# A change to a kernel

A Trainium2 kernel in raw Bass. Each change is traced through the code before it is run; then its result is given, and at the end why.

## The inputs

From the reference program:

~~~python
D_MODEL = 1024
BATCH = 1
SEQ = 512
DEPTH = 1
N_MEM = 256
CONV_CH = D_MODEL
CONV_WIDTH = 31
N_HEADS = 8
HEAD_DIM = D_MODEL // N_HEADS
ATTN_W = N_HEADS * HEAD_DIM
IDX_HEADS = 8
IDX_DIM = 64
TOPK_MAX = 256
Q_BLOCK = 128
X_HEADS = 4
X_HEAD_DIM = 128
X_W = X_HEADS * X_HEAD_DIM
D_FF = 4 * D_MODEL
EPS = 1e-6
IN_SIZES = (CONV_CH, CONV_CH, ATTN_W, ATTN_W, ATTN_W, IDX_HEADS * IDX_DIM, IDX_DIM, IDX_HEADS, D_MODEL, D_MODEL)
IN_WIDTH = sum(IN_SIZES)
ML_HEADS = 4
ML_QK = 64
ML_V = 128
ML_CONV = 4
ML_CHUNK = 64
MLA_HEADS = 8
MLA_NOPE = 64
MLA_ROPE = 32
MLA_V = 64
MLA_Q_RANK = 256
MLA_KV_RANK = 128
ROPE_THETA = 10000.0
D_FF_2 = 4 * D_MODEL
ML_WIDTH = ML_HEADS * ML_V
MLA_WIDTH = MLA_HEADS * MLA_V
MIX_WIDTH = ML_WIDTH + MLA_WIDTH
QK_COLS = 2 * ML_HEADS * ML_QK
GATE_COLS = 2 * ML_HEADS
IN_WIDTH_2 = QK_COLS + 2 * ML_WIDTH + GATE_COLS + MLA_Q_RANK + MLA_KV_RANK + MLA_ROPE
_drawn_inputs = setup_inputs
def setup_inputs(seed=0):
    out = dict(first_inputs(seed))
    for name, value in second_inputs(seed + 1).items():
        if name != "x":
            out[name + "_2"] = value
    return out
def setup_inputs(seed=0):
    import zlib
    import numpy as np
    out = dict(_drawn_inputs(seed))
    spreads = {}
    factors = {'norm_mix_g': 3.359,
     'b_gate': 8.0,
     'conv_ln_g': 5.128,
     'conv_ln_b': 5.342,
     'norm_x_g': 8.0,
     'norm_mem_g': 8.0,
     'conv_b_2': 15.195,
     'q_norm_2': 7.379,
     'kv_norm_2': 2.695,
     'norm_ffn_g': 4.187,
     'ml_head_norm_2': 7.511}
    for name, (base, spread) in spreads.items():
        noise = np.random.default_rng([zlib.crc32(name.encode()), seed]).standard_normal(out[name].shape)
        drawn = base * np.exp(spread * noise) if base else spread * noise
        out[name] = jnp.asarray(drawn.astype(out[name].dtype))
    for name, factor in factors.items():
        out[name] = (out[name] * factor).astype(out[name].dtype)
    return out
~~~

## The kernel

This version passes the check below. Parts that the changes do not touch are left out, as marked.

~~~python
from contextlib import ExitStack
import numpy as np
import concourse.bass as bass
from concourse import mybir
ALU = mybir.AluOpType
ACT = mybir.ActivationFunctionType
AX = mybir.AxisListType
F32 = mybir.dt.float32
F32R = mybir.dt.float32r
I32 = mybir.dt.int32
P = 128
D = 1024
KB = D // P
T = 512
TB = T // P
M = 256
MB = M // P
EPS = 1e-6
TAPS = 31
# ... lines 20 to 24 left out
XH = 4
# ... lines 26 to 29 left out
MLA_HEADS = 8
NOPE = 64
ROPE = 32
MLA_V = 64
# ... lines 34 to 39 stand in the diff
TAKEN_BELOW = -3.2e38
STAGES = [("MK", 4), ("MV", 4), ("QI", 4), ("KI", 1), ("C", 16), ("G", 16), ("V", 8), ("ATT", 16),
          ("CO", 8), ("AO", 8), ("MX", 8), ("QX", 4), ("OX", 4), ("FF1", 64), ("CQ", 2), ("CKV", 1),
          ("KR", 1), ("QK", 4), ("VM", 4), ("OM", 4), ("UQ", 2), ("UKV", 1), ("WO", 8), ("FF2", 64)]
CH = {}
_n = 0
for _name, _count in STAGES:
    CH[_name] = _n
    _n += _count
CHUNKS = _n
OUTS = [("MK", 4), ("MV", 2), ("QI", 4), ("KI", 1), ("C", 16), ("G", 16), ("V", 8), ("ATT", 16),
        ("CO", 8), ("AO", 8), ("MX", 8), ("QX", 4), ("OX", 8), ("FF1", 64), ("CQ", 2), ("CKV", 1),
        ("KR", 1), ("QK", 4), ("VM", 4), ("OM", 4), ("UQ", 8), ("UKV", 8), ("WO", 8), ("FF2", 64)]
O = {}
_n = 0
for _name, _count in OUTS:
    O[_name] = _n
    _n += _count
DVE_FROM = O["CO"]
# ... lines 59 to 69 left out
CONSTS = [("ident", P), ("ones", P), ("bias", T), ("maskT", P), ("misc", 8)]
# ... lines 71 to 87 left out
ln_sum logits_ready mean2 mem_added mem_scaled mem_squared mix_added mix_hi mix_ready ml_conv ml_decay
ml_den ml_diag ml_floor ml_gated ml_hi ml_inv ml_mrow ml_num ml_out ml_ready ml_root ml_rows ml_s ml_sT
ml_scale ml_spread ml_sq ml_sum ml_var norm2 o_gated o_hi o_ready ox_first pT_copied pT_ready p_inv
p_ready p_scaled pad_zeroed post_added post_first post_scaled post_summed pv_done q_moved q_roped qi_split qk_pad
# ... lines 92 to 98 stand in the diff
ML_END = ML_EVERY * (ML_HEADS - 1) - ML_LEAD + 13
LN_MEAN_AT, LN_VAR_AT, LN_SCALE_AT, LN_SILU_AT, LN_SPLIT_AT = 4, 9, 12, 16, 17
MEM_SCALE_AT = 26
def program(nc, stream, xT, memT, cols_in, consts_in, sel_in, pos_in, out):
    with ExitStack() as ctx:
# ... lines 104 to 123 left out
        values = at("values", [P, TB, D], H0)
# ... lines 125 to 127 left out
        ssq = at("ssq", [P, T], QK0 + 2048)
        sq = at("sq", [P, 2, T], QK0 + 4096)
        bias = at("bias", [P, TB, T], BIAS0)
        kxT = at("kxT", [P, XH, M], KX0)
        vx = at("vx", [P, MB, XH * P], KX0 + 4096)
# ... lines 133 to 198 left out
        mixed = at("mixed", [P, KB, T], C0)
# ... lines 200 to 206 left out
        ones = con("ones", P)
        eps = con("misc", 1, EPS_COL)
        ps = [ctx.enter_context(nc.psum_tensor(f"bank{i}", [P, 512], F32)) for i in range(8)]
        STAT = 4
# ... lines 211 to 213 left out
        chunk_done = sem("chunk_done")
        evac_act = sem("evac_act")
        evac_dve = sem("evac_dve")
# ... lines 217 to 221 left out
        sems = {n: sem(n) for n in SEMAPHORES.split()}
# ... lines 223 to 248 left out
        def _(sp):
# ... lines 250 to 254 left out
            with sp.Fori(1, CHUNKS // RING) as i:
                for j in range(RING):
                    sp.wait_ge(chunk_done, RING * i + j - (RING - 1))
# ... lines 258 to 260 left out
            for i in range(KB):
                if i in POOL_ADDS:
                    sp.wait_ge(sems["y_pool"], POOL_ADDS.index(i) + 1)
                else:
                    sp.wait_ge(sems["y_written"], len([j for j in range(i + 1) if j not in POOL_ADDS]))
# ... lines 266 to 268 left out
        def _(pool):
# ... lines 270 to 274 left out
            last = CH["FF2"] // RING
# ... lines 276 to 282 left out
            for j in range(KB):
                nc.gpsimd.tensor_tensor(res[:, j, :], res[:, j, :], col("norm_final_g", j).to_broadcast([P, T]),
                                        ALU.mult).then_inc(sems["x2_gained"], 1)
            for j in range(KB):
                pool.wait_ge(sems["x2_gained"], j + 1)
                nc.gpsimd.tensor_tensor(res[:, j, :], res[:, j, :], rstd[:, :], ALU.mult).then_inc(sems["x2_done"], 1)
# ... lines 289 to 298 left out
            for j in range(1, KB):
                pool.wait_ge(sems["post_scaled"], j + 1)
                pool.wait_ge(sems["x2_done"], KB)
# ... lines 302 to 307 left out
            for j in POOL_ADDS:
                pool.wait_ge(sems["y_scaled"], j + 1)
                nc.gpsimd.tensor_tensor(y_out[:, j, :], ffy[:, j, :], res[:, j, :], ALU.add
                                        ).then_inc(sems["y_pool"], 1)
        @block.tensor
        def _(pe):
            def mm(o, l, r, start=True, stop=True):
                return nc.tensor.matmul(o, l, r, start=start, stop=stop)
            def three(o, wh, wl, xh, xl, start, stop):
                mm(o, wh, xh, start, False)
                mm(o, wh, xl, False, False)
                return mm(o, wl, xh, False, stop)
            def bank_free(o, first=None):
                if (o if first is None else first) >= DVE_FROM + RING:
                    pe.wait_ge(evac_dve, o - RING + 1 - DVE_FROM)
                elif first is not None or RING <= o <= DVE_FROM:
                    pe.wait_ge(evac_act, o - RING + 1)
            def chunk(c, slot, o, bank, hi, lo, width=T, ready=None, base=0, first=None, ks=range(KB)):
                if ks[0] == 0:
                    pe.wait_ge(w_lo_done, c + 1)
                    if o is not None:
                        bank_free(o, first)
                for k in ks:
                    if ready is not None:
                        pe.wait_ge(ready, base + k + 1)
                    m = three(ps[bank][:, 0:width], w_slot(w_hi, slot, k), w_slot(w_lo, slot, k),
                              hi[:, k, 0:width], lo[:, k, 0:width], k == 0, k == KB - 1)
                if ks[-1] == KB - 1:
                    m.then_inc(chunk_done, 1)
            def stage(name, n, hi, lo, width=T, ready=None, base=0):
                c0, o0 = CH[name], O[name]
                if n <= RING:
                    for j in range(n):
                        chunk(c0 + j, (c0 + j) % RING, o0 + j, (o0 + j) % RING, hi, lo, width,
                              ready if j == 0 else None, base)
                    return
                with pe.Fori(0, n // RING) as i:
                    for j in range(RING):
                        chunk(RING * i + c0 + j, (c0 + j) % RING, RING * i + (o0 + j), (o0 + j) % RING,
                              hi, lo, width, ready if j == 0 else None, base, first=o0 + j)
            def token_major(c0, o0, blocks, hi, lo, ready=None, base=0, beside=None):
                for t in range(RING):
                    slot = (c0 + t) % RING
                    if beside is not None:
                        beside(t)
                    pe.wait_ge(w_lo_done, c0 + t + 1)
                    for b in range(blocks):
                        if t == 0:
                            bank_free(o0 + b)
                        for kk in range(2):
                            k = 2 * t + kk
                            if ready is not None and b == 0:
                                pe.wait_ge(ready, base + k + 1)
                            o = ps[(o0 + b) % RING][:, :]
                            xh, xl = hi[:, k, b * P:(b + 1) * P], lo[:, k, b * P:(b + 1) * P]
                            wh, wl = w_slot(w_hi, slot, kk, T), w_slot(w_lo, slot, kk, T)
# ... lines 364 to 369 stand in the diff
                    if s is not None:
# ... lines 371 to 381 stand in the diff
                    for tb in range(TB):
                        m = mm(ps[5][:, tb * P:(tb + 1) * P], ones, spread[:, tb, :])
                    m.then_inc(sems["scales_ready"], 1)
            def attend(G0, n_heads, score, value, hook=None):
# ... lines 386 to 391 left out
                def turn(n):
# ... lines 393 to 396 left out
                    for kb in range(keys_of(G, qb) // P):
                        r = slice(kb * P, (kb + 1) * P)
                        m = nc.tensor.transpose(ps[6 + U % 2][:, r], probs[:, U % 2, r], ident)
                    m.then_inc(sems["pT_ready"], 1)
                def values_out(n):
# ... lines 402 to 406 left out
                    for kb in range(nk):
                        m = mm(out_of(G)[0][:, qb * P:(qb + 1) * P], value(G, kb),
# ... lines 409 to 412 left out
                for n in range(n_units):
                    if n + 2 < n_units:
                        scores(n + 2)
                    if hook is not None:
# ... lines 417 to 424 left out
            token_major(CH["MV"], O["MV"], MB, mem_hi, mem_lo,
                        beside=lambda t: token_scales((sems["squares_added"], KB - 1), x_sq[:, 0, :], 1, t - 1))
# ... lines 427 to 430 left out
            mm(ps[4][:, 0:M], ones, mem_sq[:, 0, :])
            for b in range(MB):
# ... lines 433 to 440 left out
            m.then_inc(sems["wi_turned"], 1)
            for n in range(3 * IDX_HEADS):
# ... lines 443 to 446 left out
                o, keys, b = ps[6 + n % 2][:, 0:(qb + 1) * P], slice(0, (qb + 1) * P), slice(qb * P, (qb + 1) * P)
# ... lines 448 to 450 left out
                mm(o, qi_parts[:, h, b], ki_hi[:, keys], True, False)
                mm(o, qi_parts[r, h, b], ki_lo[r, keys], False, True).then_inc(sems["logits_ready"], 1)
            stage("C", 16, a_hi, a_lo)
            stage("G", 16, a_hi, a_lo)
            for half in range(2):
                token_major(CH["V"] + 4 * half, O["V"] + 4 * half, TB, a_hi, a_lo)
# ... lines 457 to 461 left out
            def conv_out_chunk(j, ks=range(KB)):
                c = CH["CO"] + j
                if ks[0] == 0 and j < 2:
                    pe.wait_ge(evac_act, DVE_FROM)
                elif ks[0] == 0:
                    pe.wait_ge(evac_dve, j - 1)
                chunk(c, c % RING, None, j % 2, b_hi, b_lo, ready=sems["convact_ready"] if j == 0 else None, ks=ks)
            def dsa_score(G, qb, o):
                pe.wait_ge(evac_act, O["ATT"] + 2 * G + 2)
                return mm(o, qT[:, G % 2, qb * P:(qb + 1) * P], kT[:, G % 2, 0:(qb + 1) * P])
            def dsa_hook(n):
# ... lines 473 to 479 left out
                if n in (LN_MEAN_AT, LN_VAR_AT):
                    pe.wait_ge(sems["ln_added"], (KB - 1) * (1 if n == LN_MEAN_AT else 2))
                    mm(ps[3][:, :], ones, ln_rstd[:, :]).then_inc(sems["ln_sum"], 1)
# ... lines 483 to 485 left out
            attend(DSA_G, HEADS, dsa_score,
                   lambda G, kb: values[:, kb, G * P:(G + 1) * P], dsa_hook)
# ... lines 488 to 490 left out
            pe.wait_ge(evac_dve, KB)
            stage("AO", KB, c_hi, c_lo, ready=sems["o_ready"])
            stage("MX", KB, a_hi, a_lo, ready=sems["mix_ready"])
            def xq_chunk(h, ks=range(KB)):
                if ks[0] == 0:
                    last = O["QX"] + (h - RING if h < XH - 1 else 0)
                    pe.wait_ge(evac_dve, last + 1 - DVE_FROM)
# ... lines 498 to 509 stand in the diff
                if h == 0 and qb < 2:
                    pe.wait_ge(sems["stat_root"], 3)
                return mm(o, qxT[:, h, qb * P:(qb + 1) * P], kxT[:, h, :])
            attend(X_G, XH, x_score, lambda G, kb: vx[:, kb, (G - X_G) * P:(G - X_G + 1) * P], x_hook)
            for j in range(XH):
                c = CH["OX"] + j
                pe.wait_ge(w_lo_done, c + 1)
                for r in range(2):
                    o = O["OX"] + 2 * j + r
                    bank_free(o)
                    for k in range(XH):
                        if j == 0 and r == 0:
                            pe.wait_ge(sems["o_ready"], X_G + k + 1)
                        m = three(ps[o % RING][:, :], w_slot(w_hi, c % RING, r * XH + k),
                                  w_slot(w_lo, c % RING, r * XH + k), xo_hi[:, k, :], xo_lo[:, k, :],
                                  k == 0, k == XH - 1)
                    if r == 0:
                        m.then_inc(sems["ox_first"], 1)
                m.then_inc(chunk_done, 1)
# ... lines 529 to 542 left out
            def norm_ffn(k):
                if k == KB - 1:
                    stat(3, STAT, [(sems["ssq_added"], 2 * KB, ssq[:, :])])
            feed_forward("FF1", 0, 1, norm_ffn)
            stage("CQ", 2, a_hi, a_lo, ready=sems["hg_ready"], base=2 * KB)
            stat(4, STAT, [(sems["ssq_added"], 3 * KB, ssq[:, :])])
# ... lines 549 to 552 left out
            for tb in range(TB):
                m = nc.tensor.transpose(ps[6][:, tb * P:(tb + 1) * P], ssq[:, tb * P:(tb + 1) * P], ident)
            m.then_inc(sems["rt_turned"], 1)
            stage("QK", 4, a_hi, a_lo)
            stat(6, STAT, [(sems["cq_squared"], k + 1, cq_sq[:, k, :]) for k in range(2)])
# ... lines 558 to 560 left out
            for t in range(2):
                c = CH["UQ"] + t
                pe.wait_ge(w_lo_done, c + 1)
                for j in range(4):
# ... lines 565 to 572 left out
                    if j < 3:
                        m.then_inc(sems["uq_out"], 1)
                m.then_inc(chunk_done, 1)
# ... lines 576 to 584 left out
            for j in range(TB):
# ... lines 586 to 590 left out
                m.then_inc(chunk_done if j == TB - 1 else sems["kv_values_done"], 1)
# ... lines 592 to 598 left out
            pe.wait_ge(evac_dve, O["WO"] - DVE_FROM)
# ... lines 600 to 604 left out
            def ml_step(h, st):
# ... lines 606 to 619 left out
                if 4 <= st < 4 + TB:
# ... lines 621 to 626 left out
                    part = sT[:, u % 2, 0:T - jb * P]
                    mm(num[:, jb * P:T], v_ml[:, jb, h * ML_V:(h + 1) * ML_V], part, jb == 0, jb == TB - 1)
                    for qb in range(jb, TB):
                        m = mm(dn[:, qb:qb + 1], part[:, (qb - jb) * P:(qb - jb + 1) * P], ones[:, 0:1],
                               jb == 0 and qb == 0, jb == TB - 1)
                    m.then_inc(sems["ml_out"], 1)
                if st == 8:
                    pe.wait_ge(sems["ml_sq"], h + 1)
                    pe.wait_ge(sems["ml_den"], h + 1)
                    for tb in range(TB):
                        m = mm(dn[:, TB + tb:TB + tb + 1], ml_square[:, tb * P:(tb + 1) * P], ones[:, 0:1])
                    m.then_inc(sems["ml_sum"], 1)
                if st == 10:
                    pe.wait_ge(sems["ml_spread"], h + 1)
                    for tb in range(TB):
                        m = mm(dn[:, tb * P:(tb + 1) * P], ones, ml_spread[:, tb, :])
# ... lines 643 to 646 left out
            def mla_score(G, qb, o):
# ... lines 648 to 651 left out
                return mm(o, qh[0:NOPE + ROPE, h, qb * P:(qb + 1) * P], kh[0:NOPE + ROPE, h, 0:(qb + 1) * P])
# ... lines 653 to 658 left out
            for j in range(KB):
                c, o = CH["WO"] + j, O["WO"] + j
# ... lines 661 to 663 left out
                for k in order:
                    if j == 0 and k < ML_HEADS:
                        pe.wait_ge(sems["ml_ready"], k + 1)
                    elif j == 0:
                        pe.wait_ge(sems["o_ready"], MLA_G + 2 * (k - ML_HEADS) + 2)
# ... lines 669 to 681 stand in the diff
            rounded = [0]
            def round_chunk(c, slot, turn):
                act.wait_ge(raw_landed[slot], 16 * turn)
                if not isinstance(c, int) or c >= RING:
                    act.wait_ge(chunk_done, c - (RING - 1))
# ... lines 687 to 691 left out
                    rounded[0] += 1
            def root(n, dst, bank, scale, width=T, sums=None):
                if sums is None:
                    act.wait_ge(sems["stat_ready"], n + 1 if n < 9 else n)
# ... lines 696 to 703 stand in the diff
                def exps(n):
                    U, G, qb = 4 * G0 + n, G0 + n // 4, n % 4
                    act.wait_ge(sems["s_masked"], U + 1)
                    if U >= 2:
                        act.wait_ge(sems["pT_ready"], U - 1)
                    r = slice(0, keys_of(G, qb))
                    A.activation(probs[:, U % 2, r], ps[4 + U % 2][:, r], ACT.Exp, bias=negmax[:, U % 2:U % 2 + 1],
                                 scale=-1.0, accum_out=rowsum[:, U % 2:U % 2 + 1]).then_inc(sems["p_ready"], 1)
                def turned(n):
# ... lines 713 to 716 left out
                    r = slice(0, keys_of(G, qb))
# ... lines 718 to 724 left out
                for n in range(n_units):
                    if hook is not None:
# ... lines 727 to 732 left out
                    if after is not None:
# ... lines 734 to 747 left out
            for k in range(KB):
                A.activation(x_sq[:, k, :], res[:, k, :], ACT.Square).then_inc(sems["squares"], 1)
                if k == 1:
                    empty(CH["MK"], O["MK"], kxT[:, 0, :], width=M)
                    round_to(CH["MK"] + 1)
            for j in range(1, XH):
                empty(CH["MK"] + j, O["MK"] + j, kxT[:, j, :], width=M)
                if j == 2:
                    root(0, ncol[:, :], STAT, 1.0 / D, TB)
                round_to(CH["MK"] + j + 1)
            for k in range(KB):
                act.wait_ge(sems["start_scaled"], k + 1)
                A.copy(a_hi[:, k, :], res[:, k, :]).then_inc(sems["start_hi"], 1)
# ... lines 761 to 767 stand in the diff
                act.wait_ge(chunk_done, CH["QI"] + j + 1)
                bank = ps[(O["QI"] + j) % RING]
                A.copy(qi_parts[low, 2 * j, :], bank[low, :])
                A.copy(qi_parts[high, 2 * j + 1, :], bank[high, :]).then_inc(evac_act, 1)
            round_to(CH["KI"])
            act.wait_ge(chunk_done, CH["KI"] + 1)
# ... lines 774 to 786 left out
            root(1, mem_rstd[:, :], 4, 1.0 / D, M + MB)
            for j in range(16):
                c, o = CH["C"] + j, O["C"] + j
                round_to(c)
                act.wait_ge(chunk_done, c + 1)
# ... lines 792 to 795 left out
            for j in range(16):
                c, o = CH["G"] + j, O["G"] + j
                round_to(c)
                act.wait_ge(chunk_done, c + 1)
                gate = (gate_c if j < KB else gate_a)[:, j % KB, :]
                A.activation(gate, ps[o % RING][:, :], ACT.Sigmoid, bias=col("b_gate", j)).then_inc(evac_act, 1)
            for half in range(2):
# ... lines 803 to 809 stand in the diff
                act.wait_ge(chunk_done, c + 1)
                dst = (qT if n % 2 == 0 else kT)[:, (n // 2) % 2, :]
                A.copy(dst, ps[n % 2][:, :]).then_inc(evac_act, 1)
            def dsa_hook(n):
# ... lines 814 to 820 left out
                if LN_MEAN_AT < n <= LN_MEAN_AT + KB // 2:
                    for k in range(2 * (n - LN_MEAN_AT) - 2, 2 * (n - LN_MEAN_AT)):
                        act.wait_ge(sems["centred"], k + 1)
                        A.activation(ln_sq[:, k, :], conv_io[:, k, :], ACT.Square).then_inc(sems["ln_squared"], 1)
# ... lines 825 to 848 left out
            def residual(e, hset, i, gain, dst_hi, done, src=None, gain_g=None):
                src = res if src is None else src
                act.wait_ge(*done)
                if dst_hi is not None:
                    A.activation(dst_hi[:, i, :], src[:, i, :], ACT.Copy, scale=gain).then_inc(sems["hg_hi"], 1)
                if e == 4 and i >= 2:
                    act.wait_ge(sems["post_summed"], i - 1)
# ... lines 856 to 862 stand in the diff
                        act.wait_ge(sems["ssqg_added"], i)
                    A.activation(sq_g[:, :], src[:, i, :], ACT.Square, scale=gain_g).then_inc(sems["res_sqg"], 1)
            for j in range(KB):
                round_to(CH["MX"] + j)
                residual(0, 0, j, col("norm_x_g", j), b_hi, (evac_dve, O["MX"] + j + 1 - DVE_FROM))
            round_to(CH["QX"])
            root(2, rstd[:, :], STAT, 1.0 / D)
# ... lines 870 to 873 left out
            attend(X_G, XH, x_hook)
            for j in range(KB):
                round_to(CH["OX"] + j // 2)
                residual(1, 1, j, col("norm_ffn_g", j), a_hi, (evac_dve, O["OX"] + j + 1 - DVE_FROM))
            root(3, rstd[:, :], STAT, 1.0 / D)
            def ff_group(name, s, g, last=None, beside=None):
                c0, o0 = CH[name], O[name]
                for j in range(2 * KB):
                    if beside is not None:
# ... lines 883 to 889 left out
                    if j < KB:
                        f = g * KB + (32 * s + j)
                        act.wait_ge(evac_dve, g * 16 + (o0 + j + 1 - DVE_FROM))
# ... lines 893 to 895 left out
                        A.activation(ff_f[:, j % 2, :], ff_t[:, j % 2, :], ACT.Square).then_inc(sems["f_sq"], 1)
                        act.wait_ge(sems["f_sq"], f + 1)
                        A.copy(b_hi[:, j, :], ff_f[:, j % 2, :]).then_inc(sems["f_hi"], 1)
                    elif last is not None:
                        last(j - KB, g * 16 + (o0 + j))
            def feed_forward(name, s, last, beside=None):
# ... lines 902 to 905 left out
                ff_group(name, s, FF_GROUPS - 1, last)
# ... lines 907 to 909 left out
            rr = slice(NOPE, NOPE + ROPE)
# ... lines 911 to 922 left out
            A.activation(sq[:, 0, :], sq[:, 0, :], ACT.Sqrt, bias=eps).then_inc(sems["stat_root"], 1)
            round_to(CH["CKV"])
            for i in range(3):
                act.wait_ge(evac_dve, O["CQ"] + i + 1 - DVE_FROM)
                A.activation(cq_sq[:, i, :], cq[:, i, :], ACT.Square).then_inc(sems["cq_squared"], 1)
                round_to(CH["CQ"] + 1 + i)
            act.wait_ge(evac_dve, O["KR"] + 1 - DVE_FROM)
# ... lines 930 to 953 left out
            def open_gate(j):
                act.wait_ge(evac_dve, O["OM"] + j + 1 - DVE_FROM)
# ... lines 956 to 962 left out
            for t in range(2):
                c, o = CH["UQ"] + t, O["UQ"] + 4 * t
                round_to(c)
                act.wait_ge(sems["uq_out"], 3 * t + 3)
                A.copy(qh[0:NOPE, 4 * t + 1, :], ps[(o + 2) % RING][NOPE:2 * NOPE, :]).then_inc(sems["q_moved"], 1)
                act.wait_ge(chunk_done, c + 1)
# ... lines 969 to 980 left out
            def ml_step(h, st):
# ... lines 982 to 998 left out
                if st == 7:
# ... lines 1000 to 1002 left out
                    A.activation(ml_square[:, :], ps[0][:, :], ACT.Square).then_inc(sems["ml_sq"], 1)
# ... lines 1004 to 1014 left out
            for n in range(-ML_LEAD, 0):
                ml_hook(n)
            attend(MLA_G, MLA_HEADS, after=ml_hook)
            for n in range(4 * MLA_HEADS, ML_END):
# ... lines 1019 to 1025 stand in the diff
                         (sems["post_added"], j) if j else (sems["post_first"], 1))
            root(9, rstd[:, :], STAT, 1.0 / D, sums=(sems["post_summed"], KB))
            feed_forward("FF2", 1, lambda i, o: residual(
                5, None, i, None, None, (evac_dve, o + 1 - DVE_FROM), src=ffy))
            root(10, ncol[:, :], STAT, 1.0 / D, TB)
        @block.vector
        def _(dve):
# ... lines 1033 to 1039 left out
            def spread_columns(c, dst, done):
                for tb in range(TB):
                    m = V.tensor_scalar(dst[:, tb, :], ident, c[:, tb:tb + 1], None, ALU.mult)
                m.then_inc(done, 1)
            def token_scales(n, count):
                inverse(n, ncol[:, :])
                spread_columns(ncol, spread, sems["spread_done"])
                dve.wait_ge(sems["scales_ready"], count)
# ... lines 1048 to 1051 left out
            def attend(G0, n_heads, hook=None):
                n_units = 4 * n_heads
                def mask(n):
# ... lines 1055 to 1059 left out
                    r = slice(0, keys_of(G, qb))
# ... lines 1061 to 1094 left out
            for k in range(1, KB):
                dve.wait_ge(sems["squares"], k + 1)
# ... lines 1097 to 1127 left out
            dve.wait_ge(sems["wi_turned"], 1)
            V.tensor_copy(wiT[:, :, :], ps[5][:, 0:TB * IDX_HEADS].rearrange("p (t h) -> p t h", t=TB)
                          ).then_inc(sems["wi_copied"], 1)
            dve.wait_ge(sems["wi_copied"], 1)
# ... lines 1132 to 1164 left out
            with dve.Fori(0, KB // 2) as r:
# ... lines 1166 to 1171 left out
                for k in range(TAPS):
                    for e in range(2):
# ... lines 1174 to 1182 left out
                        last = k == TAPS - 1
                        V.scalar_tensor_tensor(out=blk(conv_io, e, 0, T) if last else acc, in0=u, scalar=w,
                                               in1=acc, op0=ALU.mult, op1=ALU.add
                                               ).then_inc(sems["conv_done"] if last else sems["tap_done"], 1)
            def gate_conv(j):
                dve.wait_ge(chunk_done, CH["CO"] + j + 1)
                V.tensor_tensor(gate_c[:, j, :], ps[j % 2][:, :], gate_c[:, j, :], ALU.mult).then_inc(evac_dve, 1)
            def dsa_hook(n):
# ... lines 1191 to 1199 left out
                if n == MEM_SCALE_AT + 2:
                    for b in range(MB):
                        V.tensor_scalar(vx[:, b, :], vx[:, b, :], mem_rstd[:, M + b:M + b + 1], None, ALU.mult
# ... lines 1203 to 1223 left out
                if n in (LN_VAR_AT + 1, LN_VAR_AT + 2):
                    dve.wait_ge(sems["ln_root"], 1)
                    half = ln_rstd[:, (n - LN_VAR_AT - 1) * (T // 2):(n - LN_VAR_AT) * (T // 2)]
                    V.reciprocal(half, half).then_inc(sems["ln_inv"], 1)
# ... lines 1228 to 1241 left out
            for j in range(KB):
                dve.wait_ge(chunk_done, CH["AO"] + j + 1)
                V.tensor_tensor(gate_a[:, j, :], ps[(O["AO"] + j) % RING][:, :], gate_a[:, j, :], ALU.mult
                                ).then_inc(evac_dve, 1)
                dve.wait_ge(evac_dve, O["AO"] + j + 1 - DVE_FROM)
                V.tensor_tensor(gate_c[:, j, :], gate_c[:, j, :], gate_a[:, j, :], ALU.add).then_inc(sems["mix_added"], 1)
                dve.wait_ge(sems["mix_hi"], j + 1)
# ... lines 1249 to 1255 stand in the diff
                else:
                    dve.wait_ge(sems["ssq_added"], n)
                    V.tensor_tensor(ssq[:, :], ssq[:, :], sq[:, i % 2, :], ALU.add).then_inc(sems["ssq_added"], 1)
# ... lines 1259 to 1263 left out
            def accumulate(o, t, i, own=True):
                if own:
                    dve.wait_ge(evac_dve, o - DVE_FROM)
                V.tensor_tensor(t[:, i, :], ps_of(o), t[:, i, :], ALU.add).then_inc(evac_dve, 1)
            dve.wait_ge(x_again, 16)
            for j in range(KB):
                dve.wait_ge(chunk_done, CH["MX"] + j + 1)
# ... lines 1271 to 1274 left out
            def x_queries(h):
                dve.wait_ge(chunk_done, CH["QX"] + h + 1)
                V.tensor_tensor(qxT[:, h, :], ps[(3, 0, 1, 3)[h]][:, :], rstd[:, :], ALU.mult).then_inc(evac_dve, 1)
            def x_hook(n):
                if n % 4 == 1 and n // 4 + 1 < XH:
                    x_queries(n // 4 + 1)
            x_queries(0)
            attend(X_G, XH, x_hook)
            for j in range(KB):
                if j % 2 == 0:
                    dve.wait_ge(sems["ox_first"], j // 2 + 1)
                else:
                    dve.wait_ge(chunk_done, CH["OX"] + j // 2 + 1)
# ... lines 1288 to 1291 left out
            def ff_group(name, s, g, dst, last=None, beside=None):
                c0, o0 = CH[name], O[name]
                for j in range(2 * KB):
                    if beside is not None:
                        beside(j)
                    dve.wait_ge(chunk_done, g * 16 + (c0 + j + 1))
                    o = g * 16 + (o0 + j)
                    bank = ps[(o0 + j) % RING][:, :]
                    if j < KB:
# ... lines 1301 to 1304 left out
                        V.scalar_tensor_tensor(out=ff_t[:, j % 2, :], in0=bank, scalar=0.0, in1=rstd[:, :],
                                               op0=ALU.max, op1=ALU.mult).then_inc(evac_dve, 1)
# ... lines 1307 to 1309 left out
                    else:
                        i = j - KB
                        if s == 1 and isinstance(g, int) and g == 0:
                            V.tensor_copy(dst[:, i, :], bank).then_inc(evac_dve, 1)
                        else:
                            dve.wait_ge(evac_dve, g * 16 + (o0 + j - DVE_FROM))
                            V.tensor_tensor(dst[:, i, :], bank, dst[:, i, :], ALU.add).then_inc(evac_dve, 1)
# ... lines 1317 to 1338 left out
            def rotary(j):
# ... lines 1340 to 1343 left out
                if KB < j < KB + 3:
                    dst, turn_off, off = ((sinT, 0.0, 0.0), (cosT, 0.25, float(np.pi / 2)))[j - KB - 1]
# ... lines 1346 to 1348 left out
                    src = ang
                    for i, part in enumerate((PI_HI, PI_MID, PI_LO)):
                        stepwise(V.scalar_tensor_tensor(out=dst, in0=kq, scalar=-part, in1=src, op0=ALU.mult,
                                                        op1=ALU.add), n + 3 + i)
                        src = dst
                    stepwise(V.tensor_scalar(dst, dst, off, PI_SAFE, ALU.add, ALU.min), n + 6)
                    V.tensor_scalar(dst, dst, -PI_SAFE, None, ALU.max).then_inc(sems["angles"], 1)
# ... lines 1356 to 1363 left out
            V.tensor_tensor(sq[:, 0, :], rstd[:, :], rstd[:, :], ALU.mult).then_inc(sems["norm2"], 1)
# ... lines 1365 to 1369 left out
            V.tensor_tensor(rt[:, :], sq[:, 0, :], rstd[:, :], ALU.mult).then_inc(sems["rt_done"], 1)
            dve.wait_ge(sems["rt_done"], 1)
            for i in range(2):
                dve.wait_ge(chunk_done, CH["CQ"] + i + 1)
                V.tensor_tensor(cq[:, i, :], ps_of(O["CQ"] + i), rt[:, :], ALU.mult).then_inc(evac_dve, 1)
            dve.wait_ge(chunk_done, CH["CKV"] + 1)
            V.tensor_tensor(cq[:, 2, :], ps_of(O["CKV"]), rt[:, :], ALU.mult).then_inc(evac_dve, 1)
            dve.wait_ge(chunk_done, CH["KR"] + 1)
            V.tensor_tensor(krT[:, :], ps_of(O["KR"]), rt[:, :], ALU.mult).then_inc(evac_dve, 1)
# ... lines 1379 to 1383 left out
            for j in range(4):
                dve.wait_ge(chunk_done, CH["QK"] + j + 1)
                V.tensor_tensor(qk_in[:, j, ML_TAPS - 1:], ps_of(O["QK"] + j), rt[:, :], ALU.mult
                                ).then_inc(evac_dve, 1)
                dve.wait_ge(evac_dve, O["QK"] + j + 1 - DVE_FROM)
# ... lines 1389 to 1422 left out
            for b in range(TB):
                dve.wait_ge(chunk_done, CH["VM"] + 4)
                V.tensor_scalar(v_ml[:, b, :], ps_of(O["VM"] + b), rtcol[:, b:b + 1], None, ALU.mult
                                ).then_inc(evac_dve, 1)
# ... lines 1427 to 1431 left out
            for j in range(4):
                dve.wait_ge(chunk_done, CH["OM"] + j + 1)
                V.tensor_tensor(ogate[:, j, :], ps_of(O["OM"] + j), rt[:, :], ALU.mult).then_inc(evac_dve, 1)
            for t in range(2):
                o = O["UQ"] + 4 * t
                for i, table in enumerate((cosT, sinT)):
                    dve.wait_ge(sems["uq_out"], 3 * t + i + 1)
                    if t == 1:
                        dve.wait_ge(sems["rope_q"], 1)
                    V.tensor_tensor(rot[:, i, :], ps_of(o + i), table, ALU.mult).then_inc(evac_dve, 1)
                dve.wait_ge(evac_dve, o + 2 - DVE_FROM)
                V.tensor_tensor(qrot[:, t, :], rot[:, 0, :], rot[:, 1, :], ALU.add).then_inc(sems["rope_q"], 1)
                for i in range(2):
                    dve.wait_ge(sems["q_moved"], 2 * t + i + 1)
                    V.tensor_copy(qh[0:NOPE, 4 * t + 2 * i, :], ps_of(o + 2 + i)[0:NOPE, :]).then_inc(evac_dve, 1)
            V.tensor_copy(kh[rr, 0, :], krT[rr, :]).then_inc(sems["rope_done"], 1)
            for j in range(4):
                dve.wait_ge(sems["kv_odd"], j + 1)
                V.tensor_copy(kh[0:NOPE, 2 * j, :], ps_of(O["UKV"] + j)[0:NOPE, :]).then_inc(evac_dve, 1)
            for j in range(TB):
                if j < TB - 1:
                    dve.wait_ge(sems["kv_values_done"], j + 1)
                else:
                    dve.wait_ge(chunk_done, CH["UKV"] + 1)
                V.tensor_copy(v_mla[:, j, :], ps_of(O["UKV"] + 4 + j)).then_inc(evac_dve, 1)
# ... lines 1457 to 1459 left out
            def ml_step(h, st):
# ... lines 1461 to 1469 left out
                if 3 <= st < 3 + TB:
# ... lines 1471 to 1476 left out
                    w = slice(0, T - jb * P)
# ... lines 1478 to 1516 left out
                ml_hook(n)
            attend(MLA_G, MLA_HEADS, ml_hook)
            for n in range(4 * MLA_HEADS, ML_END):
# ... lines 1520 to 1525 stand in the diff
            for j in range(KB):
                V.scalar_tensor_tensor(out=mixed[:, j, :], in0=mixed[:, j, :], scalar=col("norm_post_mix_2", j),
                                       in1=ps[5][:, :], op0=ALU.mult, op1=ALU.mult).then_inc(sems["post_scaled"], 1)
                if j == 0:
                    dve.wait_ge(sems["x2_done"], KB)
                    dve.wait_ge(sems["post_scaled"], 1)
                    V.tensor_tensor(res[:, 0, :], res[:, 0, :], mixed[:, 0, :], ALU.add).then_inc(sems["post_first"], 1)
# ... lines 1533 to 1538 left out
            def add_last(j):
                if j not in POOL_ADDS:
                    dve.wait_ge(sems["y_scaled"], j + 1)
                    V.tensor_tensor(y_out[:, j, :], ffy[:, j, :], res[:, j, :], ALU.add).then_inc(sems["y_written"], 1)
            token_scales(10, 3)
            for j in range(KB):
                V.scalar_tensor_tensor(out=ffy[:, j, :], in0=ffy[:, j, :], scalar=col("norm_post_mlp_2", j),
                                       in1=ps[5][:, :], op0=ALU.mult, op1=ALU.mult).then_inc(sems["y_scaled"], 1)
# ... lines 1547 to 1554 left out
def _stream(i):
    w1, w2 = i["w_in"][0], i["w_in_2"][0]
    kv, chunks = i["wx_kv"][0], []
    def blocks(w, n, c0=0):
        chunks.extend(_block(w, slice(c0 + P * j, c0 + P * (j + 1))) for j in range(n))
    def rows(w, c0):
        chunks.extend(_block(w[2 * P * t:2 * P * (t + 1)], slice(c0, c0 + T)) for t in range(4))
# ... lines 1562 to 1566 left out
    blocks(kv, 4)
    rows(kv, T)
    blocks(w1, 4, qi0)
    ki = np.zeros((D, P), w1.dtype)
    ki[:, 0:IDX_DIM + IDX_HEADS] = w1[:, ki0:g0]
    blocks(ki, 1)
    for j in range(KB):
        blocks(w1, 1, cg + P * j)
        blocks(w1, 1, ca + P * j)
# ... lines 1576 to 1680 left out
~~~

## The check

Each version is built for the chip and then run in the instruction-level simulator with its race detector on. The run must end, and the outputs must be finite and agree with the reference within bounds. A version can fail by a data race, a semaphore race, a deadlock, NaN or inf, wrong values, a read of memory that it has not written, or a refusal by the build. The simulator fills memory that was never written with NaN and refuses most reads of bytes that still belong to an earlier tile.

## Change 1, to the kernel above

~~~diff
--- before.py
+++ after.py
@@ -34,6 +34,7 @@
 FF_GROUPS = 4
 RING = 4
 AHEAD = 3
+X_FILLED = (0, 2, 3, 5, 6, 7, 8, 9)
 POOL_ADDS = (0, 2, 4)
 MASKED = -3.0e38
 TAKEN = -3.4e38
@@ -92,7 +93,7 @@
 qk_silu relu_ready res_sq res_sqg rope_done rope_q rope_step row_step rstd_ready rt_cols rt_done
 rt_turned s_masked s_ready scales_ready score_added score_masked sines spread_done squares squares_added
 ssq_added ssqg_added start_hi start_ready start_scaled stat_ready stat_root tap_done topk_done topk_step
-uq_out wi_copied wi_turned x2_done x2_gained y_pool y_scaled y_written
+uq_out wi_copied wi_turned x2_done x2_gained y_pool y_scaled y_written rows_done
 """
 CO_BESIDE = 3
 ML_EVERY, ML_LEAD = 7, 2
@@ -364,6 +365,8 @@
                             mm(o, xh, wh, k == 0, False)
                             mm(o, xh, wl, False, False)
                             m = mm(o, xl, wh, False, k == KB - 1)
+                        if t == RING - 1 and b < blocks - 1:
+                            m.then_inc(sems["rows_done"], 1)
                     m.then_inc(chunk_done, 1)
             def stat(n, bank, parts, width=T):
                 for k, (s, v, part) in enumerate(parts):
@@ -371,11 +374,16 @@
                         pe.wait_ge(s, v)
                     m = mm(ps[bank][:, 0:width], ones, part, k == 0, k == len(parts) - 1)
                 m.then_inc(sems["stat_ready"], 1)
-            def token_scales(squares, src, n, part=None):
+            def token_scales(squares, src, n, part=None, last=None):
                 if part in (None, 0):
                     pe.wait_ge(*squares)
+                    if last is not None:
+                        pe.wait_ge(*last[0])
                     for tb in range(TB):
-                        m = mm(ps[STAT][:, tb:tb + 1], src[:, tb * P:(tb + 1) * P], ones[:, 0:1])
+                        b = slice(tb * P, (tb + 1) * P)
+                        m = mm(ps[STAT][:, tb:tb + 1], src[:, b], ones[:, 0:1], True, last is None)
+                        if last is not None:
+                            m = mm(ps[STAT][:, tb:tb + 1], last[1][:, b], ones[:, 0:1], False, True)
                     m.then_inc(sems["stat_ready"], 1)
                 if part in (None, 1):
                     pe.wait_ge(sems["spread_done"], n)
@@ -498,12 +506,12 @@
                 chunk(CH["QX"] + h, (CH["QX"] + h) % RING, None, (3, 0, 1, 3)[h], b_hi, b_lo,
                       ready=sems["hg_ready"] if h == 0 else None, ks=ks)
             def x_hook(n):
-                quarter = n + 2 + 4
-                if quarter < XH * 4:
+                if n in X_FILLED:
+                    quarter = 2 * 4 + X_FILLED.index(n)
                     xq_chunk(quarter // 4, range(2 * (quarter % 4), 2 * (quarter % 4) + 2))
             xq_chunk(0)
             stat(2, STAT, [(sems["ssq_added"], KB, ssq[:, :])])
-            xq_chunk(1, range(4))
+            xq_chunk(1)
             def x_score(G, qb, o):
                 h = G - X_G
                 pe.wait_ge(evac_dve, O["QX"] + h + 1 - DVE_FROM)
@@ -669,13 +677,13 @@
                     m = three(ps[o % RING][:, :], w_slot(w_hi, c % RING, k), w_slot(w_lo, c % RING, k),
                               a_hi[:, k, :], a_lo[:, k, :], k == order[0], k == order[-1])
                 m.then_inc(chunk_done, 1)
-            token_scales((sems["ssq_added"], 4 * KB), ssq, 2)
+            token_scales((sems["ssq_added"], 4 * KB - 1), ssq, 2, last=((sems["res_sq"], 4 * KB), sq[:, (KB - 1) % 2, :]))
             def norm_pre_mlp(k):
                 pe.wait_ge(sems["res_sq"], 4 * KB + k + 1)
                 mm(ps[STAT][:, :], ones, sq[:, k % 2, :], k == 0, k == KB - 1).then_inc(sems["post_summed"], 1)
             feed_forward("FF2", 1, 3, norm_pre_mlp)
             pe.wait_ge(sems["rstd_ready"], 10)
-            token_scales((sems["ssq_added"], 5 * KB), ssq, 3)
+            token_scales((sems["ssq_added"], 5 * KB - 2), ssq, 3, last=((sems["res_sq"], 6 * KB), sq[:, (KB - 1) % 2, :]))
         @block.scalar
         def _(act):
             A = nc.scalar
@@ -696,8 +704,11 @@
                 else:
                     act.wait_ge(*sums)
                 A.activation(dst, ps[bank][:, 0:width], ACT.Sqrt, bias=eps, scale=scale).then_inc(sems["stat_root"], 1)
-            def empty(c, o, dst, rows=slice(0, P), width=T):
-                act.wait_ge(chunk_done, c + 1)
+            def empty(c, o, dst, rows=slice(0, P), width=T, row_block=None):
+                if row_block is None:
+                    act.wait_ge(chunk_done, c + 1)
+                else:
+                    act.wait_ge(sems["rows_done"], row_block + 1)
                 A.copy(dst, ps[o % RING][rows, 0:width]).then_inc(evac_act, 1)
             def attend(G0, n_heads, hook=None, after=None):
                 n_units = 4 * n_heads
@@ -761,7 +772,7 @@
                 if k % 2 == 0:
                     round_to(CH["MV"] + 1 + k // 2)
             for b in range(MB):
-                empty(CH["MV"] + 3, O["MV"] + b, vx[:, b, :])
+                empty(CH["MV"] + 3, O["MV"] + b, vx[:, b, :], row_block=b if b < MB - 1 else None)
             low, high = slice(0, IDX_DIM), slice(IDX_DIM, 2 * IDX_DIM)
             for j in range(4):
                 round_to(CH["QI"] + j)
@@ -803,7 +814,8 @@
                 for t in range(4):
                     round_to(CH["V"] + 4 * half + t)
                 for b in range(TB):
-                    empty(CH["V"] + 4 * half + 3, O["V"] + 4 * half + b, values[:, b, half * T:(half + 1) * T])
+                    empty(CH["V"] + 4 * half + 3, O["V"] + 4 * half + b, values[:, b, half * T:(half + 1) * T],
+                          row_block=MB - 1 + half * (TB - 1) + b if b < TB - 1 else None)
             def empty_qk(n):
                 c = CH["ATT"] + n
                 round_to(c)
@@ -856,7 +868,7 @@
                 elif e == 5 and i < 2:
                     act.wait_ge(sems["post_summed"], KB - 1 + i)
                 elif KB * e + i >= 2:
-                    act.wait_ge(sems["ssq_added"], KB * (e if e < 5 else 4) + i - 1)
+                    act.wait_ge(sems["ssq_added"], KB * (e if e < 5 else 4) + i - 1 - (e == 5 or (e, i) == (4, 1)))
                 A.activation(sq[:, i % 2, :], src[:, i, :], ACT.Square).then_inc(sems["res_sq"], 1)
                 if gain_g is not None:
                     if i >= 1:
@@ -1019,7 +1031,12 @@
                 ml_hook(n)
             for j in range(KB):
                 round_to(CH["WO"] + j)
-                residual(3, None, j, None, None, (evac_dve, O["WO"] + j + 1 - DVE_FROM), src=mixed)
+                if j < KB - 1:
+                    residual(3, None, j, None, None, (evac_dve, O["WO"] + j + 1 - DVE_FROM), src=mixed)
+                else:
+                    act.wait_ge(chunk_done, CH["WO"] + j + 1)
+                    act.wait_ge(sems["ssq_added"], 4 * KB - 2)
+                    A.activation(sq[:, j % 2, :], ps[(O["WO"] + j) % RING][:, :], ACT.Square).then_inc(sems["res_sq"], 1)
             root(8, ncol[:, :], STAT, 1.0 / D, TB)
             for j in range(KB):
                 residual(4, 3, j, col("norm_pre_mlp_2", j), a_hi,
@@ -1249,7 +1266,9 @@
                 V.tensor_tensor(a_lo[:, j, :], gate_c[:, j, :], a_hi[:, j, :].bitcast(F32), ALU.subtract
                                 ).then_inc(sems["mix_ready"], 1)
             def add_square(e, i):
-                n = KB * (e if e < 5 else 4) + i
+                if e >= 3 and i == KB - 1:
+                    return
+                n = KB * (e if e < 5 else 4) + i - (e == 5)
                 dve.wait_ge(sems["res_sq"], KB * e + i + 1)
                 if i == 0:
                     V.tensor_copy(ssq[:, :], sq[:, 0, :]).then_inc(sems["ssq_added"], 1)
@@ -1520,6 +1539,8 @@
                 ml_hook(n)
             for j in range(KB):
                 dve.wait_ge(chunk_done, CH["WO"] + j + 1)
+                if j == KB - 1:
+                    dve.wait_ge(sems["res_sq"], 4 * KB)
                 V.tensor_copy(mixed[:, j, :], ps_of(O["WO"] + j)).then_inc(evac_dve, 1)
                 add_square(3, j)
             token_scales(8, 2)
~~~

### Trace

1. The diff, hunk by hunk.
- `X_FILLED`: eight unit numbers for the cross-attention hook on PE.
- `rows_done`: one more semaphore.
- `token_major`: on its last trip, each block but the last increments `rows_done`.
- `token_scales`: optional `last` operand, a second accumulating matmul into bank `STAT` = 4.
- `x_hook`, `xq_chunk(1)`: query chunk 1 is done whole before `attend`; chunks 2 and 3 at the `X_FILLED` units.
- `token_scales` calls for n = 2 and 3: `ssq` now lacks the last square; `sq[:, 1, :]` is added by PE.
- `empty`, MV and V evacuation: `rows_done` replaces `chunk_done` for all blocks but the last.
- `residual`: the `ssq_added` wait drops by one for e = 5 and for (4, 1).
- WO loop on ScalarE: j = 7 squares straight from PSUM.
- `add_square`: skips i = 7 for e >= 3; e = 5 counts from one lower.
- VectorE WO loop: j = 7 waits for `res_sq` 32 before its copy.

2. Numbers: O gives QI 6, C 11, G 27, V 43, ATT 51, CO 67 (= `DVE_FROM`), AO 75, MX 83, QX 91, OX 95, FF1 103, CQ 167, WO 199, FF2 207. Banks are o % 4, except in ATT, CO and QX.

3. Do the `rows_done` counts match? PE calls with more than one block, in order: MV (2 blocks, value 1), V half 0 (values 2 to 4), V half 1 (5 to 7), then any later token-major stage. ScalarE: MV b = 0 waits 0+1 = 1. V half 0, b = 0 waits (1+0+0)+1 = 2, b = 2 waits 4. Half 1, b = 0 waits 5, b = 2 waits 7. Only PE increments. The increment sits on `m`, the last `mm(o, xl, wh, False, k == KB - 1)` of that block at t = 3, k = 7, so the block is complete.

4. Does reading early collide in PSUM? MV uses banks 0 and 1, a V half banks 3, 0, 1, 2. While ScalarE reads block b, PE writes only later blocks' banks. The next half reuses a bank after `bank_free`, that is `evac_act`, unchanged. No collision.

5. Can the destination be overwritten too early? The only PE work between block b's increment and the old `chunk_done` is the rest of that token-major pass: reads of hi, lo and the weight slots. `values` for half 0 was already written while half 1 and ATT still needed `a_hi`, so it does not alias `a_hi`/`a_lo`. For `vx` at KX0+4096, against `mem_hi`/`mem_lo`, the addresses are left out. `kxT`, directly below it, was already written while MV still had to read those buffers; no printed line shows an overlap.

6. Do the `ssq_added` counts agree? Stages e = 0, 1, 2 give 24. For e = 3, n = 24+i; i = 1 waits 25; i = 6 waits 30 and makes 31; i = 7 returns. PE waits `4 * KB - 1` = 31 and `res_sq` 32. For e = 5, n = 32+i-1: i = 0 copies and makes 32, i = 1 waits 32, i = 6 waits 37 and makes 38. PE waits `5 * KB - 2` = 38 and `res_sq` 48. Squares number 8 per stage for six stages, so 48 is the last one.

7. Is `sq` overwritten before its reader is finished? Stage 3, j = 7 writes slot 1 after 30, which includes i = 5, the slot's previous holder. Stage 4, i = 0 waits 31, which includes i = 6. Stage 4, i = 1 also waits only 31, yet slot 1 now holds the i = 7 square that PE reads in `token_scales`. Does anything order that? ScalarE runs `root(8, ...)` first, which waits `stat_ready` 9, incremented by the final matmul of that read. The skill's TensorE page states that matmuls start and end in program order, so all eight reads are over. Stage 5, i = 2 waits 32 (i = 0 added); i = 7 waits 37 (i = 5 added); i = 0, 1 stay with `post_summed` 7 and 8. All reuse is covered.

8. `ssq` itself: VectorE's stage 5 copy waits `res_sq` 41, and ScalarE gets there only after `root(8)`. Ordered after PE's read.

9. Is the split accumulation right? Each tb does (start, no stop), then (no start, stop), on the same column, before the next tb starts. The Trainium skill's PSUM page says a `first_mm` clears bits over the whole bank but leaves data, so the next column's start harms only groups still open; none is. Operands are slices [128, 128] of `sq`, allocated in the same form as `ssq`. Legal. The `last is None` path keeps start and stop True.

10. WO j = 7, bank 206 % 4 = 2. ScalarE waits `chunk_done` CH["WO"]+8, then `ssq_added` 30, then squares the bank. VectorE waits `res_sq` 32 before `tensor_copy` from it, so the two engines never share the bank at once. PE refills it at o = 210 after `evac_dve` 140, the copy's own count, which follows the square. No cycle: ScalarE needs 30, made by VectorE at i = 5; VectorE's i = 6 needs `res_sq` 31, already given by j = 6.

11. The removed square had a side effect: ScalarE's j = 7 waited for VectorE's copy, and VectorE then waited for ScalarE. Is `mixed[:, 7, :]` still complete before the scaling reads it? VectorE goes through `token_scales(8, 2)`: `spread_done` on a later VectorE instruction, then a wait for `scales_ready`, which PE gives only after `spread_done`. The queue is strict FIFO, and `spread_columns` itself signals four writes with one increment on the last, so that round trip covers the copy. Pool reads `mixed` after `post_scaled`. Closed.

12. Query chunks: `X_FILLED.index` yields quarters 8 to 15. Chunk 2 runs at n = 0, 2, 3, 5 and chunk 3 at 6 to 9, each in ks order 0-1, 2-3, 4-5, 6-7. Chunk 2 starts two units earlier than before: bank 1, with a wait for `evac_dve` 89+1-67 = 23, the MX output in bank 1. Chunk 3 begins at n = 6 as before, after `evac_dve` 25. Chunk 2 still ends at n = 5, where VectorE's `x_queries(2)` wants it; chunk 1 ends earlier. Chunks complete in order, so `chunk_done` stays exact.

13. Could n = 0 hang? PE now waits `w_lo_done` for QX+2 before `turn(0)`. Where ScalarE rounds that chunk depends on lines left out. Its ring condition is `chunk_done` QX-1, that is MX 6 done, so the slot is free. If the rounding came at a unit after ScalarE needs `pT_ready`, it would deadlock. The printed lines do not show that, and the output bank of `attend` is left out too. This stays open as the main doubt.

14. Weighing: counts, bank use and buffer reuse close on printed lines. The riskiest new access is PE's read of `sq[:, 1, :]` against stage 4's overwrite, closed by `root(8, ...)` waiting on `stat_ready`. The residual doubt is the earlier weight wait at n = 0. The forecast is a pass.

Verdict before the run: it passes the check (chance of passing: 77 in 100).

### Result

The version passed the check.

## Why change 1 passed

A near version failed with a data race:

~~~text
PsumBankConflict: PSUM bank conflict (core 0): Activation READ(bank2) and the earlier DVE READ(bank2) both use PSUM bank 2, partitions 0-31, and nothing orders them: the earlier instruction is DVE instruction #1219 and engine Activation is only synchronized with DVE instructions through #1217.
Prior Instruction I-11435 : DVE TensorCopy wait:S[chunk_done]>=192 out=[dt.float32@mixed_136_set+3584:[[4096, 128], [1, 512]]] in=[dt.float32@bank2_set:[[512, 128], [1, 512]]]  update:S[evac_dve]++1
[cut]
~~~

From that version to this one:

~~~diff
--- before.py
+++ after.py
@@ -869,5 +869,5 @@
                     act.wait_ge(sems["post_summed"], KB - 1 + i)
                 elif KB * e + i >= 2:
-                    act.wait_ge(sems["ssq_added"], KB * (e if e < 5 else 4) + i - 1 - (e == 5))
+                    act.wait_ge(sems["ssq_added"], KB * (e if e < 5 else 4) + i - 1 - (e == 5 or (e, i) == (4, 1)))
                 A.activation(sq[:, i % 2, :], src[:, i, :], ACT.Square).then_inc(sems["res_sq"], 1)
                 if gain_g is not None:
@@ -1540,4 +1540,6 @@
             for j in range(KB):
                 dve.wait_ge(chunk_done, CH["WO"] + j + 1)
+                if j == KB - 1:
+                    dve.wait_ge(sems["res_sq"], 4 * KB)
                 V.tensor_copy(mixed[:, j, :], ps_of(O["WO"] + j)).then_inc(evac_dve, 1)
                 add_square(3, j)
~~~

The easiest place to break is the last WO chunk, output 206 in bank 2. ScalarE now squares straight from PSUM, `A.activation(sq[:, j % 2, :], ps[(O["WO"] + j) % RING][:, :], ACT.Square)`, after `chunk_done` 192 and `ssq_added` 30. VectorE copies the same bank after `chunk_done` 192. Neither of those waits orders the two reads.

The line that does is `dve.wait_ge(sems["res_sq"], 4 * KB)`: the copy waits for 32, the count the square itself raises. The near version lacks it, and its message names this pair: Activation READ and DVE READ of bank 2, with the `TensorCopy` into `mixed` waiting on `chunk_done` >= 192. The rule is in the message and in the PSUM skill page, which counts reads against reads as a collision.

The other differing line matters too. By the code, `ssq_added` stands at 31 when stage 4 begins, and the 32nd increment comes only with stage 5. The near version's (4, 1) wait was 32 + 1 - 1 = 32, likely a deadlock behind the race (not run that far). This version waits for 31. Slot 1 of `sq` is then protected by `root(8, ...)`, which waits for `stat_ready` 9 before stage 4 overwrites what PE read.

The trace in hindsight. The forecast was right. Step 10 decided it: copy after square through `res_sq` 32, and PE's refill at output 210 after `evac_dve` 140, which that copy raises. Step 7 covers the reuse of `sq`, though it does not say that a wait of 32 at (4, 1) could not be met before stage 5. 

Steps 5 and 13 left doubts on unprinted lines: the addresses of `mem_hi` and `mem_lo`, ScalarE's rounding, and the bank `attend` writes. The pass settles them for the simulator: no deadlock from query chunk 2 starting at n = 0, and no race from the earlier row-block evacuation. It settles nothing about the chip.

To carry over. When a second engine starts reading a PSUM bank directly, check that one engine's read is ordered after the other's (here by a wait on a count the other's read raises), since waiting on the same matmul orders neither. When an increment is dropped from a running count, recheck every later wait on that count.
